# A change to a kernel

A Trainium2 kernel in raw Bass. Each change is traced through the code before it is run; then its result is given, and at the end why.

## The inputs

From the reference program:

~~~python
D_MODEL = 1024
BATCH = 1
SEQ = 256
DEPTH = 2
D_MIX = D_MODEL
MLA_HEADS = 8
NOPE_DIM = 64
ROPE_DIM = 32
V_DIM = 64
QK_DIM = NOPE_DIM + ROPE_DIM
Q_RANK = 256
KV_RANK = 128
MLA_WIDTH = MLA_HEADS * V_DIM
LRU_WIDTH = D_MIX - MLA_WIDTH
LRU_BLOCKS = 8
LRU_BLOCK = LRU_WIDTH // LRU_BLOCKS
CONV_WIDTH = 4
LRU_C = 8.0
IN_SPLITS = (Q_RANK, Q_RANK + KV_RANK, Q_RANK + KV_RANK + ROPE_DIM,
             Q_RANK + KV_RANK + ROPE_DIM + LRU_WIDTH)
IN_COLS = Q_RANK + KV_RANK + ROPE_DIM + 2 * LRU_WIDTH
D_FF = 2816
N_EXPERTS = 8
TOP_K = 2
D_FF_EXPERT = 3584
N_DENSE = (DEPTH + 1) // 2
N_MOE = DEPTH // 2
ROPE_THETA = 10000.0
Q_BLOCK = 128
EPS = 1e-6
kernel_name = "hymba_mla_rglru_moe_adaln_trunk"
~~~

The reference program's inputs, by name, type and shape:

~~~text
x: float32 [1, 256, 1024]
c: float32 [1, 1024]
positions: int32 [1, 256]
w_ada: float32 [2, 2, 1024, 3072]
b_ada: float32 [2, 2, 3072]
norm_gain: float32 [2, 2, 1024]
w_in: float32 [2, 1024, 1440]
latent_gain: float32 [2, 384]
w_q_up: float32 [2, 256, 768]
w_kv_up: float32 [2, 128, 1024]
q_gain: float32 [2, 96]
k_gain: float32 [2, 96]
conv_w: float32 [2, 4, 512]
conv_b: float32 [2, 512]
w_a: float32 [2, 8, 64, 64]
b_a: float32 [2, 512]
w_x: float32 [2, 8, 64, 64]
b_x: float32 [2, 512]
lru_lambda: float32 [2, 512]
out_gain: float32 [2, 1024]
w_out: float32 [2, 1024, 1024]
ffn_w_gate: float32 [1, 1024, 2816]
ffn_w_up: float32 [1, 1024, 2816]
ffn_w_down: float32 [1, 2816, 1024]
router_w: float32 [1, 1024, 8]
moe_w_gate: float32 [1, 8, 1024, 3584]
moe_w_up: float32 [1, 8, 1024, 3584]
moe_w_down: float32 [1, 8, 3584, 1024]
~~~

## The kernel

This version passes the check below. Parts that the changes do not touch are left out, as marked.

~~~python
from contextlib import ExitStack
import numpy as np
import concourse.bass as bass
from concourse import mybir
from concourse.alu_op_type import AluOpType as ALU
F32 = mybir.dt.float32
F32R = mybir.dt.float32r
I32 = mybir.dt.int32
U32 = mybir.dt.uint32
ACT = mybir.ActivationFunctionType
AX = mybir.AxisListType.X
P = 128
EPS = 1e-6
# ... lines 14 to 19 left out
SPLITS = 3
# ... lines 21 to 25 left out
def trunk(nc, x_in, c_in, pos_in, w_ada, b_ada, norm_gain, w_in, latent_gain, w_q_up, w_kv_up, q_gain, k_gain,
          conv_w, conv_b, w_a, b_a, w_x, b_x, lru_lambda, out_gain, w_out, ffn_gate, ffn_up, ffn_down,
          router_w, moe_gate, moe_up, moe_down, out):
    _, SEQ, D = x_in.shape
# ... lines 30 to 33 left out
    LRU = conv_w.shape[2]
    TAPS = conv_w.shape[1]
    QK = q_gain.shape[1]
    NOPE = 64
    ROPE = QK - NOPE
    HALF = ROPE // 2
    H = w_q_up.shape[2] // QK
    V = w_kv_up.shape[2] // H - NOPE
    RAW = Q_RANK + KV_RANK
    D_FF = ffn_gate.shape[2]
# ... lines 44 to 46 left out
    NT = SEQ // P
    KD = D // P
    LT = LRU // P
    FW = FT * P
    CHUNKS = D_FF // FW
    EW = EFT * P
# ... lines 53 to 57 left out
    with ExitStack() as ctx:
        def sb(name, cols, dt=F32):
# ... lines 60 to 65 left out
        def sem(name):
            if name not in sems:
                sems[name] = ctx.enter_context(nc.semaphore(name))
            return sems[name]
        ps = ctx.enter_context(nc.psum_tensor("ps", [P, 8, 512], F32))
        PIECE = KD * EW
        HALFP = PIECE // 2
        arena = sb("arena", SLOTS * PIECE)
        CELL = 3 * D
        CELLS = SLOTS * PIECE // CELL
        WORK0 = 3
        work = arena[:, WORK0 * CELL:CELLS * CELL]
        x = sb("x", NT * D)[:, :].rearrange("p (t d) -> p t d", t=NT)
        hT, hTr = (v[:, :].rearrange("p (k n) -> p k n", k=KD) for v in two_views("hT", KD * SEQ))
        F, Fr = two_views("F", 3724)
        ident = sb("ident", P)
# ... lines 82 to 84 left out
        ones = sb("ones", P)
        zero = sb("zero", 2)
        iota = sb("iota", SEQ)
        colA = sb("colA", 126)
        colB = sb("colB", 96)
        adav = sb("adav", 4 * 24)[:, :].rearrange("p (a n) -> p a n", a=4)
        adaA = sb("adaA", 4 * KD)[:, :].rearrange("p (a n) -> p a n", a=4)
        cact = sb("cact", KD)
        hb = sb("hb", 16)
        m2ls = sb("m2ls", 2 * LT)
        st = sb("st", 48)
        rs = sb("rs", 48)
        mx = sb("mx", 2 * H)
        den = sb("den", 2 * H)
        mark = sb("mark", 16)
# ... lines 100 to 106 left out
        def part(buf, at, *dims):
            n = int(np.prod(dims))
            v = buf[:, at:at + n]
            if len(dims) == 1:
                return v
            names = "abcd"[:len(dims)]
            return v.rearrange(f"p ({' '.join(names)}) -> p {' '.join(names)}",
                               **{k: d for k, d in zip(names[1:], dims[1:])})
        xn = part(F, 0, NT, D)
# ... lines 116 to 124 left out
        tri = part(F, 3596, P)
        lq = part(arena, CELLS * CELL, LT, SEQ)
        wq = part(work, 0, 2, H * QK)
# ... lines 128 to 134 stand in the diff
        v_sb = part(work, 8704, NT, H * V)
        s1 = part(work, 9728, H, SEQ)
        s0 = part(work, 11776, H, P)
        sq = part(work, 9728, NT, 1280)
# ... lines 139 to 151 stand in the diff
        rowsC = part(work, 5 * P, QK)
        f_tg = part(F, 0, FT * SEQ)
        f_hid = part(F, FT * SEQ, FT * SEQ)
# ... lines 155 to 170 left out
        gacc = lq.rearrange("p i n -> p (i n)")
# ... lines 172 to 179 left out
        C0, NG, OG, LG, CW, CB, BA, BX, LM = 0, 8, 40, 56, 62, 94, 102, 110, 118
        SPLIT0, TOKENS = CELLS, CELLS + 2 * SPLITS * HALFP // CELL
        def place(cell, cols):
            if cell < CELLS:
                return arena[:, cell * CELL:cell * CELL + cols]
            if cell < TOKENS:
                return split[:, (cell - SPLIT0) * CELL:(cell - SPLIT0) * CELL + cols]
            return tokens[:, 0:cols]
        units = [("g", 0), ("u", 0)]
        for c in range(1, CHUNKS):
            units += [("g", c), ("u", c), ("d", c - 1)]
        units.append(("d", CHUNKS - 1))
# ... lines 192 to 237 stand in the diff
            pieces += [("g", c), ("u", c), ("d", c - 1)]
        pieces.append(("d", ECHUNKS - 1))
        NP = len(pieces)
# ... lines 241 to 247 stand in the diff
            if kind in n_dma:
                total[cell] = total.get(cell, 0) + 16 * n_dma[kind]
                landed[kind, a, i] = (cell, total[cell])
        for kind, a, i, cell, _ in late:
# ... lines 252 to 254 left out
        def fill_sem(cell):
            return sem("small_in" if cell is None else f"place{cell}_in")
        def late_sem(cell):
            return sem(f"late{cell}_in")
        def wait_fill(eng, kind, a, i):
            cell, value = landed[kind, a, i]
            eng.wait_ge(late_sem(cell) if (kind, a) == ("ada", 2) else fill_sem(cell), value)
# ... lines 262 to 267 stand in the diff
                    w_ada[0, a, k0 * P:(k0 + n) * P, 2 * D:].rearrange("(k p) n -> p k n", p=P))
        def unit(kind, c):
            at = (WORK0 + 2 * (c % 3)) * CELL + "gud".index(kind) * HALFP
# ... lines 271 to 278 left out
        def piece_half(j):
            j = j % HP
            at = piece_slot(j // 2) * PIECE + (j % 2) * HALFP
            return arena[:, at:at + HALFP]
        def bank2(b, n=2):
            return ps[:, b:b + n, :].rearrange("p b n -> p (b n)")
        up_done = {c: 2 * pieces.index(("u", c)) + 1 for c in range(ECHUNKS)}
        turn_after = {up_done[c] + (2 if c < ECHUNKS - 1 else 1): c for c in range(ECHUNKS)}
        GATHER_AFTER = up_done[ECHUNKS - 1]
# ... lines 288 to 293 stand in the diff
            sp.dma_start(x[:, :, :], x_in[0].rearrange("(t p) d -> p t d", p=P)).then_inc(sem("x_in"), 16)
            def piece(i, e):
                kind, c = pieces[i]
                at = piece_slot(i) * PIECE
                es = bass.ds(e, 1)
                if kind == "d":
                    src = moe_down[0, es, c * EW:(c + 1) * EW, :].rearrange("e (f p) n -> p (e f) n", p=P)
                    dst = part(arena, at, EFT, D)
                else:
                    w = moe_gate if kind == "g" else moe_up
                    src = w[0, es, :, c * EW:(c + 1) * EW].rearrange("e (k p) f -> p (e k) f", p=P)
                    dst = part(arena, at, KD, EW)
                sp.dma_start(dst, src).then_inc(sem(f"piece{piece_slot(i)}_in"), 16)
            for n, (kind, a, i, cell, waits) in enumerate(fills):
# ... lines 308 to 314 left out
                if kind == "ffn":
                    f = slice(i * FW, (i + 1) * FW)
                    for u, src, dims in (("g", ffn_gate[0][:, f].rearrange("(k p) f -> p k f", p=P), (KD, FW)),
                                         ("u", ffn_up[0][:, f].rearrange("(k p) f -> p k f", p=P), (KD, FW)),
                                         ("d", ffn_down[0][f, :].rearrange("(f p) n -> p f n", p=P), (FT, D))):
                        sp.dma_start(part(unit(u, i), 0, *dims), src).then_inc(sem(f"ffn_{u}{i % 3}_in"), 16)
                    continue
                s = fill_sem(cell)
                if kind == "ada":
                    w = ada_cols(a)
                    sp.dma_start(place(cell, w), w_ada[a // 2, a % 2, i * P:(i + 1) * P, 0:w]).then_inc(s, 16)
# ... lines 326 to 331 stand in the diff
                        .then_inc(s, 16)
                elif kind == "wout":
# ... lines 334 to 337 left out
                else:
                    sp.dma_start(wq, w_q_up[a].rearrange("(k p) n -> p k n", p=P)).then_inc(s, 16)
                    sp.dma_start(wkv, w_kv_up[a]).then_inc(s, 16)
# ... lines 341 to 387 left out
                    pool.wait_ge(sem("f_lo"), 3 * CHUNKS)
# ... lines 389 to 398 left out
                g.memset(mark[:, 0:1], 0.0).then_inc(sem("wbd_zero"), 1)
# ... lines 400 to 415 left out
        def _(pe):
            mm = nc.tensor.matmul
            tr = nc.tensor.transpose
            def ada_rows(k):
                w = place(wait_fill(pe, "ada", 0, k), 2 * D)
# ... lines 421 to 423 left out
                last.then_inc(sem("ada_row"), 1)
# ... lines 425 to 428 left out
            def ada_reduce(acc, n, bank, last_step):
                pe.wait_ge(sem("ada_step"), last_step)
                for j in range(n):
# ... lines 432 to 449 stand in the diff
                                  ident[:, :])
                last.then_inc(sem("res_ps"), 1)
            def mixer(l):
# ... lines 453 to 461 left out
                    row_columns(rowbuf, 6).then_inc(sem("ada_red"), 1)
                h_ready(2 * l)
                parts = []
# ... lines 465 to 469 left out
                def recurrent(which, k):
                    b0 = (6, 0)[which]
# ... lines 472 to 477 left out
                for i in range(4):
                    parts.append(part(place(wait_fill(pe, "win", l, i), 2 * IN_COLS), 0, 2, IN_COLS))
# ... lines 480 to 485 left out
                    for k in pair:
                        last = recurrent(0, k)
# ... lines 488 to 493 stand in the diff
                                          cn[:, t, c * P:(c + 1) * P], ident[:, :])
# ... lines 495 to 500 stand in the diff
                for t, (bq, bk) in enumerate(((4, 2), (6, 0))):
                    if t == 1:
# ... lines 503 to 567 left out
                last.then_inc(sem("o_ps"), 1)
# ... lines 569 to 575 left out
                for half in range(2):
# ... lines 577 to 579 left out
                    for h in range(4 * half, 4 * half + 4):
                        for kt in range(NT):
# ... lines 582 to 614 stand in the diff
                    mm(out_, h, xl, start=False, stop=False, skip_group_check=True)
                    return mm(out_, lo, xh, start=False, stop=last_, skip_group_check=True)
                for n, (kind, c) in enumerate(units):
# ... lines 618 to 624 stand in the diff
                        for f in range(FT):
                            fs = slice(f * SEQ, (f + 1) * SEQ)
# ... lines 627 to 630 left out
                        last.then_inc(sem("f_wused"), 1)
# ... lines 632 to 634 left out
                    for f in range(FT):
                        for k in range(KD):
                            if n == 0 and f == 0 and k % 4 == 0:
                                pe.wait_ge(sem("hl"), k // 4 + 1)
                            last = triple(ps[:, 2 * (c % 2) + (kind == "u"), f * SEQ:(f + 1) * SEQ],
# ... lines 640 to 649 stand in the diff
                for t in range(NT):
                    for k in range(KD):
# ... lines 652 to 740 left out
                    last.then_inc(sem("w_used"), 1)
# ... lines 742 to 768 left out
        def _(act):
# ... lines 770 to 793 left out
            A(m2ls[:, :], m2ls[:, :], ACT.Exp, scale=-1.0).then_inc(sem("a_set"), 1)
# ... lines 795 to 797 left out
            A(identr[:, :], ident[:, :], ACT.Copy).then_inc(sem("a_set"), 1)
            A(maskr, mask, ACT.Copy).then_inc(sem("a_set"), 1)
            roots = [0]
            def root(n, at=0):
                roots[0] += 1
                act.wait_ge(sem("ms"), roots[0])
                A(rs[:, at:at + n], st[:, at:at + n], ACT.Sqrt).then_inc(sem("root"), 1)
# ... lines 805 to 815 stand in the diff
                if meanwhile:
# ... lines 817 to 828 stand in the diff
                last.then_inc(sem("yg_a"), 1)
            def mixer(l):
                norm(2 * l)
                for t in range(NT):
                    act.wait_ge(sem("cn"), 2 * l + t + 1)
                    for i, (a, b) in enumerate(((0, Q_RANK), (Q_RANK, RAW), (RAW, LAT))):
                        last = A(sq[:, t, a:b], cn[:, t, a:b], ACT.Square, scale=float((b - a) ** -0.5),
                                 accum_out=st[:, 32 + 3 * t + i:33 + 3 * t + i])
# ... lines 837 to 839 left out
                act.wait_ge(sem("rec_ps"), 2 * l + 1)
                A(xp[:, :, TAPS - 1:], bank2(6).rearrange("p (i n) -> p i n", i=LT), ACT.Copy).then_inc(sem("xp"), 1)
                act.wait_ge(sem("xp"), l + 1)
                for i in range(LT):
                    last = A(lx[:, i, :], xp[:, i, 0:SEQ], ACT.Identity, bias=colA[:, CB + 4 * l + i:CB + 4 * l + i + 1],
                             scale=colA[:, CW + 16 * l + i:CW + 16 * l + i + 1])
                last.then_inc(sem("tap0"), 1)
                act.wait_ge(sem("rec_ps"), 2 * l + 2)
# ... lines 848 to 884 left out
                def exps(n, buf, b0, keys, at, heads):
                    act.wait_ge(sem("nmax"), 3 * l + n + 1)
                    per = 512 // keys
                    for h in heads:
                        src = ps[:, b0 + (h - heads[0]) // per, (h % per) * keys:(h % per + 1) * keys]
                        last = A(buf[:, h, :], src, ACT.Exp, bias=mx[:, at + h:at + h + 1], scale=SCALE,
                                 accum_out=den[:, at + h:at + h + 1])
# ... lines 892 to 905 left out
                A(PT[:, 0, :, :].rearrange("p h n -> p (h n)"), bank2(4), ACT.Copy).then_inc(sem("pT_a"), 1)
                exps(1, s1, 6, SEQ, 0, list(range(0, 4)))
                exps(2, s1, 0, SEQ, 0, list(range(4, 8)))
                act.wait_ge(sem("pT_ps"), 3 * l + 3)
                A(PT[:, 1, 4:8, :].rearrange("p h n -> p (h n)"), ps[:, 6, :], ACT.Copy).then_inc(sem("pT_a"), 1)
# ... lines 911 to 934 stand in the diff
                    act.wait_ge(sem(f"ffn_{kind}{c % 3}_in"), 16 * (c // 3 + 1))
                    if n >= SPLITS:
                        act.wait_ge(sem("f_wused"), n - SPLITS + 1)
                    A(wh[:, n % SPLITS, :], unit(kind, c), ACT.Copy).then_inc(sem("f_hi"), 1)
# ... lines 939 to 947 left out
                        act.wait_ge(sem("f_wused"), n + 1)
# ... lines 949 to 953 left out
                act.wait_ge(sem("f_wused"), len(units))
# ... lines 955 to 972 left out
                act.wait_ge(sem("w_used"), p * HP + j + 1)
# ... lines 974 to 987 left out
                        act.wait_ge(sem("w_used"), p * HP + j + 1 + SPLITS)
# ... lines 989 to 1003 left out
        def _(dve):
            v = nc.vector
            chain = [0]
            def link(ins):
                chain[0] += 1
                ins.then_inc(sem("dve"), 1)
                dve.wait_ge(sem("dve"), chain[0])
            roots = [0]
            def steps(kind, a, ks):
                for k in ks:
                    n = step[kind, a, k]
                    if kind == "ada":
                        w = place(wait_fill(dve, "ada", a, k), ada_cols(a))
                        acc = place(landed["ada", a, 0][0], ada_cols(a))
                    else:
                        if a == 0:
                            dve.wait_ge(sem("gate_in"), 16 * len(GATE[0]))
                        else:
                            dve.wait_ge(sem("late_gate_in"), 16 * len(GATE[1]))
                        k0, _, cell, at = [g for g in GATE[a] if g[0] <= k][-1]
                        w = place(cell, CELL)[:, at + (k - k0) * D:at + (k - k0 + 1) * D]
                        acc = gacc
                    if k == 0:
                        ins = v.tensor_scalar(acc, w, cact[:, 0:1], None, ALU.mult)
                    else:
                        ins = v.scalar_tensor_tensor(out=acc, in0=w, scalar=cact[:, k:k + 1], in1=acc, op0=ALU.mult,
# ... lines 1030 to 1048 stand in the diff
            v.tensor_copy(gainc[0:QK, 0:4], ps[0:QK, 0, 224:228])
            v.tensor_copy(colB[:, :], ps[:, 0, P:P + 96]).then_inc(sem("cols_in"), 1)
            dve.wait_ge(sem("cols_in"), 1)
# ... lines 1052 to 1056 left out
            v.tensor_copy(mark[:, 4:5], cact[:, 0:1]).then_inc(sem("setup"), 1)
            dve.wait_ge(sem("g0"), 5)
            v.tensor_copy(cpad[:, :, 31], cact[:, :]).then_inc(sem("cpad"), 1)
# ... lines 1060 to 1062 left out
            for i in range(4):
# ... lines 1064 to 1077 left out
                if i == 1:
# ... lines 1079 to 1095 left out
                        link(v.tensor_scalar(ang[:, j, :, :], ang[:, j, :, :], -3.1415925, 3.1415925, ALU.max, ALU.min))
                    v.tensor_copy(mark[:, 5:6], cact[:, 0:1]).then_inc(sem("ang"), 1)
                if i == 2:
# ... lines 1099 to 1138 stand in the diff
                for j in range(KD // 2, KD):
# ... lines 1140 to 1152 stand in the diff
                for i in range(2):
                    g1, g2 = (gains[:, 2 * l + i:2 * l + i + 1, a:a + HALF].broadcast_to([P, NT, HALF])
                              for a in (0, HALF))
# ... lines 1156 to 1166 left out
            def mixer(l):
                norm(2 * l)
                if l == 0:
# ... lines 1170 to 1176 stand in the diff
                    dve.wait_ge(sem("lat_ps"), 2 * l + t + 1)
                    v.tensor_copy(cn[:, t, :], ps[:, 4 + t, 0:LAT]).then_inc(sem("cn"), 1)
                dve.wait_ge(sem("cn"), 2 * l + 2)
# ... lines 1180 to 1186 left out
                v.tensor_scalar(st[:, 40:46], lat, EPS, None, ALU.add).then_inc(sem("ms"), 1)
                dve.wait_ge(sem("root"), roots[0])
# ... lines 1189 to 1226 left out
                    last.then_inc(sem("ms"), 1)
                    roots[0] += 1
                    dve.wait_ge(sem("root"), roots[0])
# ... lines 1230 to 1258 left out
                dve.wait_ge(sem("lt"), 2 * l + 2)
                link(v.scalar_tensor_tensor(out=lq2, in0=la, scalar=1.0, in1=lr, op0=ALU.add, op1=ALU.mult))
# ... lines 1261 to 1317 stand in the diff
                    v.tensor_tensor(wl[:, n % SPLITS, :], unit(*units[n]), wh[:, n % SPLITS, :].bitcast(F32),
                                    ALU.subtract).then_inc(sem("f_lo"), 1)
# ... lines 1320 to 1328 left out
                for n, (kind, c) in enumerate(units):
# ... lines 1330 to 1342 left out
                        steps("gate", 1, range(3 * c, min(3 * c + 3, KD)))
                    if kind == "d" and 1 <= c < 1 + KD:
                        steps("ada", 2, (c - 1,))
                gate_value(1)
# ... lines 1347 to 1352 stand in the diff
                    last = v.tensor_scalar(gate_cols[:, j, :], ones[:, :], adav[:, 3, 16 + j:17 + j], None, ALU.mult)
                last.then_inc(sem("gate_cols"), 1)
# ... lines 1355 to 1481 left out
                        dve.wait_ge(sem("w_used"), (p + 1) * HP + SPLITS)
# ... lines 1483 to 1493 left out
def kernel(**inputs):
# ... lines 1495 to 1498 left out
    for name in _INS:
        a = np.ascontiguousarray(inputs[name])
        arrays[f"in_{name}"] = a
        args.append(nc.dram_tensor(f"in_{name}", a.shape, mybir.dt.from_np(a.dtype), kind="ExternalInput").ap())
    shape = arrays["in_x"].shape
    args.append(nc.dram_tensor("out_x", shape, F32, kind="ExternalOutput").ap())
# ... lines 1505 to 1507 left out
~~~

## The check

Each version is built for the chip and then run in the instruction-level simulator with its race detector on. The run must end, and the outputs must be finite and agree with the reference within bounds. A version can fail by a data race, a semaphore race, a deadlock, NaN or inf, wrong values, a read of memory that it has not written, or a refusal by the build. The simulator fills memory that was never written with NaN and refuses most reads of bytes that still belong to an earlier tile.

## Change 1, to the kernel above

~~~diff
--- before.py
+++ after.py
@@ -128,7 +128,6 @@
         wkv = part(work, 1536, H * (NOPE + V))
         wbd = part(work, 2560, 2, LT, P)
         kT = part(work, 3584, H, SEQ)
-        mT = part(work, 3584, KD, SEQ)
         qn = part(work, 5632, NT, H, QK)
         kn = part(work, 7168, NT, H, QK)
         PT = part(work, 5632, NT + 1, H, P)
@@ -139,13 +138,14 @@
         rope_tmp = part(work, 12288, 2, H, ROPE)
         cn = part(work, 12800, NT, LAT)
         osb = part(F, 1792, NT, H, V)
-        rbc = part(work, 9728, SEQ)
+        yx = part(F, 1792, 2, 512)
         lx = part(work, 13632, LT, SEQ)
         la = part(work, 14656, LT, SEQ)
         li = part(work, 15680, LT, SEQ)
         lr = part(work, 16704, LT, SEQ)
         lq2 = part(work, 0, LT, SEQ)
         qT = hT
+        mT = hT
         ygT = hT
         rowsA = part(work, 0, P)
         rowsB = part(work, P, P)
@@ -192,46 +192,48 @@
         SS0 = (0, 1, 2, TOKENS, 5, 6, 7, 8)
         fills = [("ada", 0, k, c, []) for k, c in enumerate(SS0)]
         fills += [("win", 0, i, SPLIT0 + i, []) for i in range(4)]
+        fills += [("gate", 0, i, None, [("ada_row", 6)] if i == 3 else []) for i in range(5)]
+        fills += [("bias", 0, 0, None, [])]
         fills += [("small", 0, 0, None, [("wbd_zero", 1)])]
-        fills += [("gate", 0, i, None, []) for i in range(4)]
         fills += [("ada", 1, k, c, w) for k, (c, w) in enumerate((
-            (TOKENS, [("ada_row", 4)]), (0, []), (1, []), (2, []), (0, [("ada_step", 2)]), (1, [("ada_step", 3)]),
-            (2, [("ada_step", 4)])))]
-        fills += [("gate", 0, i, None, [("ada_step", i + 1)]) for i in (4, 5)]
-        fills += [("ada", 1, 7, 12, [("rec_ps", 2)])]
+            (TOKENS, []), (0, []), (1, []), (2, []), (12, [("rec_ps", 2)])))]
         fills += [("wout", 0, i, SPLIT0 + i, []) for i in range(3)]
-        GATE = (((0, 1, 0, 2 * D), (1, 1, 1, 2 * D), (2, 1, 2, 2 * D), (3, 1, TOKENS, 2 * D), (4, 2, 0, 0), (6, 2, 1, 0)),
+        fills += [("ada", 1, k, c, w) for k, c, w in (
+            (5, 0, [("ada_step", 8 + 2)]), (6, 1, [("ada_step", 8 + 3)]), (7, 2, [("ada_step", 8 + 4)]))]
+        GATE = (((0, 1, 1, 2 * D), (1, 1, 2, 2 * D), (2, 1, TOKENS, 2 * D), (3, 3, 5, 0), (6, 2, 6, 0)),
                 ((0, 3, 1, 0), (3, 3, 2, 0), (6, 2, 0, 0)))
-        STEPS = [("ada", 1, k) for k in range(KD)] + [("gate", 0, k) for k in range(KD)]
+        STEPS = [("gate", 0, k) for k in range(KD)] + [("ada", 1, k) for k in range(KD)]
         STEPS += [("gate", 1, k) for k in range(KD)] + [("ada", 2, k) for k in range(KD)]
         STEPS += [("ada", 3, k) for k in range(KD)]
         step = {name: n + 1 for n, name in enumerate(STEPS)}
-        late = [("gate", 1, i, None, [("ada_step", step["gate", 0, KD - 1]), ("ada_red", 2)] if i == 0 else [])
+        late = [("gate", 1, i, None, [("ada_step", step["ada", 1, KD - 1])] if i == 0 else [])
                 for i in range(3)]
         late += [("ada", 2, k, (0, 1, 2, 1, 2, 1, 2, 1)[k],
                   [("ada_step", step["gate", 1, KD - 1] if k == 0 else step["gate", 1, 5] if k < 3 else
                     step["ada", 2, k - 2])]) for k in range(KD)]
         ffn = [("ffn", 0, c, WORK0 + 2 * (c % 3),
-                [("f_lo", units.index(("d", c - 3)) + 1) if c >= 3 else ("wout_done", 1)]) for c in range(CHUNKS)]
+                [("f_lo", units.index(("d", c - 3)) + 1)] if c >= 3 else
+                ([("o_ps", 2), ("rec", 1)], [], [("wout_done", 5)])[c]) for c in range(CHUNKS)]
         fills += ffn
         last_unit2 = units.index(("d", 8)) + 1
         fills += [
             ("win", 1, 1, 7, [("f_lo", last_unit2)]),
             ("win", 1, 3, 8, []),
-            ("small", 1, 0, None, [("wbd_zero", 2)]),
             ("win", 1, 2, 2, [("ada_step", step["ada", 2, 6])]),
             ("win", 1, 0, 1, [("ada_step", step["ada", 2, 7])]),
-            ("ada", 3, 0, TOKENS, [("f_wused", 3 * CHUNKS)]),
-            ("ada", 3, 1, 12, []),
-            ("ada", 3, 2, 5, []),
-            ("ada", 3, 3, 6, []),
-            ("ada", 3, 4, 0, [("ada_red", 5)]),
+            ("bias", 2, 0, None, [("f_wused", 3 * CHUNKS)]),
+            ("ada", 3, 0, TOKENS, []),
+            ("ada", 3, 2, 12, []),
+            ("ada", 3, 3, 5, []),
+            ("ada", 3, 4, 6, []),
+            ("ada", 3, 1, 0, [("grow_ps", 2)]),
+            ("small", 1, 0, None, [("wbd_zero", 2)]),
+            ("ada", 3, 5, 0, [("ada_step", step["ada", 3, 1])]),
+            ("ada", 3, 6, 12, [("ada_step", step["ada", 3, 2])]),
+            ("ada", 3, 7, 5, [("ada_step", step["ada", 3, 3])]),
             ("wout", 1, 0, 9, []),
             ("wout", 1, 1, 10, []),
             ("wout", 1, 2, 11, []),
-            ("ada", 3, 5, 12, [("ada_step", step["ada", 3, 1])]),
-            ("ada", 3, 6, 5, [("ada_step", step["ada", 3, 2])]),
-            ("ada", 3, 7, 6, [("ada_step", step["ada", 3, 3])]),
         ]
         pieces = [("g", 0), ("u", 0)]
         for c in range(1, ECHUNKS):
@@ -241,7 +243,7 @@
         HP = 2 * NP
         assert NP % SLOTS == 0 and HP % SPLITS == 0
         for i in range(SLOTS):
-            fills.append(("moe", 0, i, None, {0: [("rec_ps", 4)], 2: [("rec", 2)], 3: [("wout_done", 2)]}.get(i, [])))
+            fills.append(("moe", 0, i, None, {0: [("rec_ps", 4)], 2: [("rec", 2)], 3: [("o_ps", 4)], 5: [("wout_done", 13)]}.get(i, [])))
         n_dma = {"ada": 1, "win": 1, "wout": 1, "small": 6}
         landed, total = {}, {}
         for kind, a, i, cell, _ in fills:
@@ -262,6 +264,8 @@
             return cell
         def ada_cols(a):
             return 2 * D if a < 2 else 3 * D
+        def gate_home(a):
+            return place(0, CELL)[:, 2 * D:] if a == 0 else place(11, CELL)[:, 2 * D:]
         def gate_piece(a, i):
             k0, n, cell, at = GATE[a][i]
             return (part(place(cell, CELL)[:, at:at + n * D], 0, n, D),
@@ -288,6 +292,7 @@
         SWT_AFTER = SPLIT_H_AFTER = GATHER_AFTER + 2
         assert (ECHUNKS - 1) % 2 == 0
         silu_after = {j: c for c, j in up_done.items()}
+        rec_ms = (7, 16)
         block = ctx.enter_context(nc.Block())
         @block.sync
         def _(sp):
@@ -326,6 +331,9 @@
                 elif kind == "gate":
                     dst, src = gate_piece(a, i)
                     sp.dma_start(dst, src).then_inc(sem("gate_in"), 16)
+                elif kind == "bias":
+                    sp.dma_start(gate_home(a), b_ada[a // 2, a % 2, 2 * D:].unsqueeze(0).broadcast_to([P, D]))\
+                        .then_inc(sem("bias_in"), 16)
                 elif kind == "win":
                     sp.dma_start(part(place(cell, 2 * IN_COLS), 0, 2, IN_COLS),
                                  w_in[a, i * 2 * P:(i + 1) * 2 * P, :].rearrange("(k p) n -> p k n", p=P))\
@@ -432,18 +440,25 @@
                     last = mm(ps[:, bank, j:j + 96], acc[:, j * P:(j + 1) * P], ones[:, 0:96],
                               start=True, stop=True)
                 last.then_inc(sem("ada_red"), 1)
-            def norm_transposes(n):
-                pe.wait_ge(sem("xn"), n + 1)
-                for j in range(KD):
-                    for t in range(NT):
-                        last = tr(ps[:, j // 2, (j % 2) * SEQ + t * P:(j % 2) * SEQ + (t + 1) * P],
+            def norm_transposes(n, meanwhile=None):
+                b0 = 4 * (n % 2)
+                for t in range(NT):
+                    pe.wait_ge(sem("xn"), 2 * n + t + 1)
+                    for j in range(KD):
+                        last = tr(ps[:, b0 + j // 2, (j % 2) * SEQ + t * P:(j % 2) * SEQ + (t + 1) * P],
                                   xn[:, t, j * P:(j + 1) * P], ident[:, :])
+                    if t == 0 and meanwhile:
+                        meanwhile()
                 last.then_inc(sem("xT_ps"), 1)
+            def gate_row_sums(acc, bank):
+                for half in range(2):
+                    last = mm(ps[:, bank + half, :], ones[:, :], acc[:, 512 * half:512 * half + 512], start=True, stop=True)
+                last.then_inc(sem("grow_ps"), 1)
             def h_ready(n):
                 pe.wait_ge(sem("hT_act"), n + 1)
                 pe.wait_ge(sem("hT_dve"), n + 1)
             def residual_transposes(n):
-                pe.wait_ge(sem("yg"), n + 1)
+                pe.wait_ge(sem("yg"), 1)
                 for t in range(NT):
                     for j in range(KD):
                         last = tr(ps[:, 2 * t + j // 4, (j % 4) * P:(j % 4 + 1) * P], ygT[:, j, t * P:(t + 1) * P],
@@ -488,6 +503,8 @@
                     if i == 3:
                         last.then_inc(sem("rec_ps"), 1)
                         pe.wait_ge(sem("cn"), 2 * l + 2)
+                        if l == 0:
+                            pe.wait_ge(sem("gate_ok"), 1)
                         for c in range(3):
                             for t in range(NT):
                                 last = tr(ps[:, 2 + c // 2, (c % 2) * SEQ + t * P:(c % 2) * SEQ + (t + 1) * P],
@@ -495,6 +512,9 @@
                         last.then_inc(sem("cT_ps"), 1)
                     for k in pair:
                         last = recurrent(1, k)
+                    if l == 0 and i == 2:
+                        pe.wait_ge(sem("ada_step"), step["gate", 0, KD - 1])
+                        gate_row_sums(gacc, 2)
                 last.then_inc(sem("rec_ps"), 1)
                 pe.wait_ge(sem("cT"), l + 1)
                 wait_fill(pe, "small", l, 0)
@@ -582,33 +602,38 @@
                             last = mm(ps[:, 3, h * V:(h + 1) * V], PT[:, 1 + kt, h, :], v_sb[:, kt, h * V:(h + 1) * V],
                                       start=(kt == 0), stop=(kt == NT - 1))
                 last.then_inc(sem("o_ps"), 1)
-                pe.wait_ge(sem("recsq"), l + 1)
-                pe.wait_ge(sem("o_sb"), 2 * l + 1)
-                for i in range(LT):
-                    last = mm(ps[:, 2, 0:SEQ], ones[:, :], la[:, i, :], start=(i == 0), stop=(i == LT - 1))
-                last.then_inc(sem("rss_ps"), 1)
-                pe.wait_ge(sem("on"), l + 1)
+                pe.wait_ge(sem("o_sb"), 2 * l + 2)
                 for i in range(LT):
                     for t in range(NT):
                         last = tr(ps[:, i // 2, (i % 2) * SEQ + t * P:(i % 2) * SEQ + (t + 1) * P],
                                   osb[:, t, 2 * i:2 * i + 2, :].rearrange("p a b -> p (a b)"), ident[:, :])
                 last.then_inc(sem("onT_ps"), 1)
-                if l == 1:
-                    ada_reduce(place(landed["ada", 3, 0][0], 3 * D), 3 * KD, 3, step["ada", 3, KD - 1])
-                pe.wait_ge(sem("mT"), l + 1)
                 parts = [part(place(wait_fill(pe, "wout", l, i), 3 * D), 0, 3, D) for i in range(3)]
-                for j in range(KD):
-                    for k in range(KD):
-                        last = mm(ps[:, 4 + j // 2, (j % 2) * SEQ:(j % 2 + 1) * SEQ],
-                                  parts[k // 3][:, k % 3, j * P:(j + 1) * P], mT[:, k, :],
-                                  start=(k == 0), stop=(k == KD - 1))
-                    if l == 0 and j == 5:
-                        ada_reduce(place(TOKENS, 3 * D), 2 * KD, 3, step["ada", 1, KD - 1])
-                        ada_reduce(gacc, KD, 2, step["gate", 0, KD - 1])
-                last.then_inc(sem("wout_done"), 1)
-                residual_transposes(2 * l)
+                def project(t, half, k0, bank):
+                    for k in range(k0, k0 + LT):
+                        last = mm(ps[:, bank, :], mT[:, k, t * P:(t + 1) * P],
+                                  parts[k // 3][:, k % 3, half * 512:(half + 1) * 512], start=(k == k0),
+                                  stop=(k == k0 + LT - 1))
+                    last.then_inc(sem("wout_done"), 1)
+                pe.wait_ge(sem("mT_a"), 2 * l + 1)
+                pe.wait_ge(sem("mT_d"), l + 1)
+                for t in range(NT):
+                    for half in range(2):
+                        project(t, half, 0, 4 + 2 * t + half)
+                pe.wait_ge(sem("recsq"), l + 1)
+                for t in range(NT):
+                    for i in range(LT):
+                        last = mm(ps[:, 3, t:t + 1], la[:, i, t * P:(t + 1) * P], ones[:, 0:1],
+                                  start=(i == 0), stop=(i == LT - 1))
+                last.then_inc(sem("rss_ps"), 1)
+                pe.wait_ge(sem("mT_a"), 2 * l + 2)
+                for t in range(NT):
+                    for half in range(2):
+                        if t == 1 and half == 1:
+                            pe.wait_ge(sem("ms"), rec_ms[l])
+                        project(t, half, LT, 2 * t + half)
             def dense():
-                norm_transposes(1)
+                norm_transposes(1, lambda: ada_reduce(place(TOKENS, 3 * D), 2 * KD, 0, step["ada", 1, KD - 1]))
                 def triple(out_, w, xh, xl, first, last_):
                     h, lo = (s[:, w[0], w[1]:w[1] + P] for s in (wh, wl))
                     mm(out_, h, xh, start=first, stop=False, skip_group_check=True)
@@ -618,7 +643,7 @@
                     if n == len(units) - 1:
                         pe.wait_ge(sem("f_hid"), c + 1)
                         ada_reduce(gacc, KD, 2, step["gate", 1, KD - 1])
-                        ada_reduce(place(landed["ada", 2, 0][0], 3 * D), 3 * KD, 3, step["ada", 2, KD - 1])
+                        ada_reduce(place(0, 3 * D), 2 * KD, 3, step["ada", 2, KD - 1])
                     pe.wait_ge(sem("f_lo"), n + 1)
                     if kind == "d":
                         pe.wait_ge(sem("fl"), c + 1)
@@ -640,10 +665,13 @@
                                           (n % SPLITS, k * FW + f * P), hh[:, k, :], hl[:, k, :], k == 0, k == KD - 1)
                     last.then_inc(sem("f_wused"), 1)
                 residual_transposes(1)
+                gate_row_sums(place(0, CELL)[:, 2 * D:], 4)
             def experts():
-                for i in range(SPLITS):
-                    mm(ps[:, 7, 0:1], ident[:, :], zero[:, 0:1], start=True, stop=True).then_inc(sem("w_used"), 1)
-                norm_transposes(3)
+                def behind_first_tile():
+                    for i in range(SPLITS):
+                        mm(ps[:, 0, 0:1], ident[:, :], zero[:, 0:1], start=True, stop=True).then_inc(sem("w_used"), 1)
+                    ada_reduce(place(TOKENS, 3 * D), 3 * KD, 1, step["ada", 3, KD - 1])
+                norm_transposes(3, behind_first_tile)
                 h_ready(3)
                 pe.wait_ge(sem("consts"), 4)
                 pe.wait_ge(sem("rw_in"), 16)
@@ -805,11 +833,11 @@
             def norm(n, meanwhile=None):
                 if n == 0:
                     act.wait_ge(sem("x_in"), 16)
-                else:
-                    act.wait_ge(sem("x_new"), n)
-                for t in range(NT):
+                for t in range(NT):
+                    if n:
+                        act.wait_ge(sem("x_new"), 2 * (n - 1) + t + 1)
                     A(xn[:, t, :], x[:, t, :], ACT.Square, accum_out=st[:, t:t + 1]).then_inc(sem("ss_n"), 1)
-                root(NT)
+                    root(1, t)
                 if n == 0:
                     act.wait_ge(sem("ada_row"), KD)
                     A(rowbuf, ps[:, 7, :], ACT.Copy).then_inc(sem("row_sb"), 1)
@@ -817,12 +845,13 @@
                     meanwhile()
                 act.wait_ge(sem("xT_ps"), n + 1)
                 act.wait_ge(sem("mod"), n + 1)
+                b0 = 4 * (n % 2)
                 for j in range(KD // 2):
-                    last = A(hT[:, j, :], ps[:, j // 2, (j % 2) * SEQ:(j % 2 + 1) * SEQ], ACT.Identity,
+                    last = A(hT[:, j, :], ps[:, b0 + j // 2, (j % 2) * SEQ:(j % 2 + 1) * SEQ], ACT.Identity,
                              bias=adav[:, n, j:j + 1], scale=adaA[:, n, j:j + 1])
                 last.then_inc(sem("hT_act"), 1)
             def gate_evac(n):
-                act.wait_ge(sem("gate_ok"), n + 1)
+                act.wait_ge(sem("gate_ok"), 2)
                 for j in range(KD // 2):
                     last = A(ygT[:, j, :], ps[:, 4 + j // 2, (j % 2) * SEQ:(j % 2 + 1) * SEQ], ACT.Copy,
                              scale=adav[:, n, 16 + j:17 + j])
@@ -911,24 +940,22 @@
                 act.wait_ge(sem("lq_free"), l + 1)
                 act.wait_ge(sem("lt"), 2 * l + 2)
                 A(lq, la, ACT.Sqrt).then_inc(sem("lroot"), 1)
-                act.wait_ge(sem("rec"), l + 1)
-                A(la, lx, ACT.Square).then_inc(sem("recsq"), 1)
-                act.wait_ge(sem("o_sb"), 2 * l + 2)
-                for t in range(NT):
-                    last = A(PT[:, t, 0:H // 2, :].rearrange("p h n -> p (h n)"),
-                             osb[:, t, :, :].rearrange("p h n -> p (h n)"), ACT.Square,
-                             accum_out=st[:, t:t + 1])
-                last.then_inc(sem("ss_o"), 1)
-                root(NT)
-                act.wait_ge(sem("rbc_ms"), l + 1)
-                A(rbc, rbc, ACT.Sqrt).then_inc(sem("rbc_root"), 1)
                 act.wait_ge(sem("onT_ps"), l + 1)
                 for i in range(2):
                     last = A(mT[:, i, :], ps[:, 0, i * SEQ:(i + 1) * SEQ], ACT.Copy,
                              scale=colA[:, OG + 8 * l + i:OG + 8 * l + i + 1])
                 last.then_inc(sem("mT_a"), 1)
-                act.wait_ge(sem("wout_done"), l + 1)
-                gate_evac(2 * l)
+                for t in range(NT):
+                    A(part(work, (12800, 16704)[t], H * V), osb[:, t, :, :].rearrange("p h n -> p (h n)"), ACT.Square,
+                      accum_out=st[:, t:t + 1]).then_inc(sem("ss_o"), 1)
+                root(NT)
+                act.wait_ge(sem("rec"), l + 1)
+                for i in range(LT):
+                    last = A(mT[:, LT + i, :], lx[:, i, :], ACT.Copy,
+                             scale=colA[:, OG + 8 * l + LT + i:OG + 8 * l + LT + i + 1])
+                last.then_inc(sem("mT_a"), 1)
+                A(la, lx, ACT.Square).then_inc(sem("recsq"), 1)
+                root(NT, 4)
             def dense():
                 def high(n):
                     kind, c = units[n]
@@ -1030,19 +1057,18 @@
                                                      op1=ALU.add)
                     ins.then_inc(sem("ada_step"), 1)
                     dve.wait_ge(sem("ada_step"), n)
-            def rstd(n, inv):
+            def rstd(n, inv, at=0, src=None):
                 roots[0] += 1
-                v.tensor_scalar(st[:, 0:n], st[:, 0:n], inv, EPS, ALU.mult, ALU.add).then_inc(sem("ms"), 1)
+                v.tensor_scalar(st[:, at:at + n], st[:, at:at + n] if src is None else src, inv, EPS, ALU.mult, ALU.add)\
+                    .then_inc(sem("ms"), 1)
                 dve.wait_ge(sem("root"), roots[0])
-                link(v.reciprocal(rs[:, 0:n], rs[:, 0:n]))
-            def normalise(n):
-                dve.wait_ge(sem("ss_n"), 2 * (n + 1))
-                rstd(NT, 1.0 / D)
+                link(v.reciprocal(rs[:, at:at + n], rs[:, at:at + n]))
+            def normalise(n, t):
+                dve.wait_ge(sem("ss_n"), 2 * n + t + 1)
+                rstd(1, 1.0 / D, t)
                 if n == 0:
                     dve.wait_ge(sem("x_in"), 16)
-                for t in range(NT):
-                    last = v.tensor_scalar(xn[:, t, :], x[:, t, :], rs[:, t:t + 1], None, ALU.mult)
-                last.then_inc(sem("xn"), 1)
+                v.tensor_scalar(xn[:, t, :], x[:, t, :], rs[:, t:t + 1], None, ALU.mult).then_inc(sem("xn"), 1)
             dve.wait_ge(sem("cols_ps"), 1)
             dve.wait_ge(sem("g0"), 5)
             v.tensor_copy(colA[:, :], ps[:, 0, 0:126])
@@ -1099,40 +1125,42 @@
                     dve.wait_ge(sem("a_set"), 4)
                     v.tensor_copy(mark[:, 6:7], cact[:, 0:1]).then_inc(sem("setup"), 1)
                 if i == 3:
-                    normalise(0)
+                    normalise(0, 0)
+                    normalise(0, 1)
             def modulation(a):
-                dve.wait_ge(sem("ada_red"), (1, 2, 5, 6)[a])
+                dve.wait_ge(sem("ada_red"), (1, 2, 4, 5)[a])
                 if a == 0:
                     link(v.tensor_tensor(adav[:, 0, 0:16].rearrange("p (r i) -> p r i", r=4),
                                          ps[:, 6, 0:32].rearrange("p (i r) -> p r i", i=4)[:, 0:4, :],
                                          colB[:, 0:16].rearrange("p (r i) -> p r i", r=4), ALU.add))
                 else:
-                    n = ada_cols(a) // P
-                    last = v.tensor_tensor(adav[:, a, 0:n], ps[:, 3, 0:n], colB[:, 24 * a:24 * a + n], ALU.add)
-                    if a == 2:
-                        last.then_inc(sem("gate_ok"), 1)
-                        dve.wait_ge(sem("gate_ok"), 3)
-                    else:
-                        link(last)
+                    n = 3 * KD if a == 3 else 2 * KD
+                    link(v.tensor_tensor(adav[:, a, 0:n], ps[:, (0, 0, 3, 1)[a], 0:n], colB[:, 24 * a:24 * a + n], ALU.add))
                 v.scalar_tensor_tensor(out=adaA[:, a, :], in0=adav[:, a, 8:16], scalar=1.0,
                                        in1=colA[:, NG + 8 * a:NG + 8 * a + 8], op0=ALU.add, op1=ALU.mult)\
                     .then_inc(sem("mod"), 1)
             def gate_value(a):
-                dve.wait_ge(sem("ada_red"), 3 + a)
+                dve.wait_ge(sem("ada_red"), 3)
                 v.tensor_tensor(adav[:, a, 16:24], ps[:, 2, 0:KD], colB[:, 24 * a + 16:24 * a + 24], ALU.add)\
                     .then_inc(sem("gate_ok"), 1)
-                dve.wait_ge(sem("gate_ok"), a + 1)
+                dve.wait_ge(sem("gate_ok"), 2)
+            def gate_broadcast(a, bank):
+                dve.wait_ge(sem("grow_ps"), a // 2 + 1)
+                dve.wait_ge(sem("bias_in"), 16 * (a // 2 + 1))
+                v.tensor_tensor(gate_home(a), bank2(bank), gate_home(a), ALU.add).then_inc(sem("gate_ok"), 1)
             def norm(n, meanwhile=None):
-                if n:
-                    normalise(n)
-                if n == 0:
-                    modulation(0)
+                if n == 2:
+                    normalise(2, 0)
+                    normalise(2, 1)
+                if n in (0, 1, 3):
+                    modulation(n)
                 if meanwhile:
                     meanwhile()
                 dve.wait_ge(sem("xT_ps"), n + 1)
                 dve.wait_ge(sem("mod"), n + 1)
+                b0 = 4 * (n % 2)
                 for j in range(KD // 2, KD):
-                    last = v.tensor_scalar(hT[:, j, :], ps[:, j // 2, (j % 2) * SEQ:(j % 2 + 1) * SEQ],
+                    last = v.tensor_scalar(hT[:, j, :], ps[:, b0 + j // 2, (j % 2) * SEQ:(j % 2 + 1) * SEQ],
                                            adaA[:, n, j:j + 1], adav[:, n, j:j + 1], ALU.mult, ALU.add)
                 last.then_inc(sem("hT_dve"), 1)
             def residual(n):
@@ -1140,13 +1168,12 @@
                     last = v.tensor_scalar(ygT[:, j, :], ps[:, 4 + j // 2, (j % 2) * SEQ:(j % 2 + 1) * SEQ],
                                            adav[:, n, 16 + j:17 + j], None, ALU.mult)
                 link(last)
-                dve.wait_ge(sem("yg_a"), n + 1)
+                dve.wait_ge(sem("yg_a"), 1)
                 v.tensor_copy(mark[:, 7:8], cact[:, 0:1]).then_inc(sem("yg"), 1)
-                dve.wait_ge(sem("res_ps"), n + 1)
-                for t in range(NT):
-                    last = v.tensor_tensor(x[:, t, :], x[:, t, :], bank2(2 * t), ALU.add)
-                last.then_inc(sem("x_new"), 1)
-                dve.wait_ge(sem("x_new"), n + 1)
+                dve.wait_ge(sem("res_ps"), 1)
+                for t in range(NT):
+                    v.tensor_tensor(x[:, t, :], x[:, t, :], bank2(2 * t), ALU.add).then_inc(sem("x_new"), 1)
+                dve.wait_ge(sem("x_new"), 2 * n + 2)
             def bc(col, n):
                 return col.unsqueeze(2).broadcast_to([P, col.shape[1], n])
             def rope_tables(l):
@@ -1170,7 +1197,9 @@
                     dve.wait_ge(sem("gains_in"), 64)
                 rope_tables(l)
                 if l == 0:
-                    steps("ada", 1, range(6))
+                    steps("gate", 0, range(KD))
+                    steps("ada", 1, range(3))
+                    gate_broadcast(0, 2)
                 else:
                     steps("ada", 3, range(KD))
                 for t in range(NT):
@@ -1261,57 +1290,67 @@
                 link(v.scalar_tensor_tensor(out=lr, in0=lq2, scalar=-2.0, in1=lr, op0=ALU.add, op1=ALU.mult))
                 dve.wait_ge(sem("rg"), 2 * l + 2)
                 link(v.scalar_tensor_tensor(out=li, in0=li, scalar=1.0, in1=lx, op0=ALU.add, op1=ALU.mult))
+                if l == 0:
+                    steps("ada", 1, (3,))
                 dve.wait_ge(sem("pT_ps"), 3 * l + 2)
                 v.tensor_copy(PT[:, 1:3, 0:4, :], ps[:, 4:6, :].rearrange("p b (h n) -> p b h n", h=4))\
                     .then_inc(sem("pT_d"), 1)
                 dve.wait_ge(sem("pT_ps"), 3 * l + 3)
                 v.tensor_copy(PT[:, 2, 4:8, :].rearrange("p h n -> p (h n)"), ps[:, 7, :]).then_inc(sem("pT_d"), 1)
-                link(v.tensor_tensor(li, li, lr, ALU.mult))
+                dve.wait_ge(sem("p"), 3 * l + 3)
+                v.tensor_tensor(li, li, lr, ALU.mult)
+                link(v.reciprocal(den[:, :], den[:, :]))
+                def heads_out(t):
+                    dve.wait_ge(sem("o_ps"), 2 * l + t + 1)
+                    v.tensor_tensor(osb[:, t, :, :], ps[:, 2 + t, :].rearrange("p (h n) -> p h n", h=H),
+                                    bc(den[:, (1 - t) * H:(2 - t) * H], V), ALU.mult).then_inc(sem("o_sb"), 1)
+                heads_out(0)
                 dve.wait_ge(sem("lroot"), l + 1)
-                link(v.tensor_scalar(la, lr, -2.0, -1.0, ALU.mult, ALU.add))
+                v.tensor_scalar(la, lr, -2.0, -1.0, ALU.mult, ALU.add)
                 link(v.tensor_tensor(li, li, lq, ALU.mult))
+                heads_out(1)
                 for i in range(LT):
+                    if i == 2:
+                        dve.wait_ge(sem("onT_ps"), l + 1)
+                        for c in range(2, LT):
+                            last = v.tensor_scalar(mT[:, c, :], ps[:, 1, (c - 2) * SEQ:(c - 1) * SEQ],
+                                                   colA[:, OG + 8 * l + c:OG + 8 * l + c + 1], None, ALU.mult)
+                        last.then_inc(sem("mT_d"), 1)
                     last = v.tensor_tensor_scan(lq[:, i, :], la[:, i, :], li[:, i, :], 0.0, ALU.mult, ALU.add)
                 link(last)
                 v.scalar_tensor_tensor(out=lx, in0=lq, scalar=-0.5, in1=gr, op0=ALU.mult, op1=ALU.mult)\
                     .then_inc(sem("rec"), 1)
-                dve.wait_ge(sem("p"), 3 * l + 3)
-                link(v.reciprocal(den[:, :], den[:, :]))
-                for t in range(NT):
-                    dve.wait_ge(sem("o_ps"), 2 * l + t + 1)
-                    v.tensor_tensor(osb[:, t, :, :], ps[:, 2 + t, :].rearrange("p (h n) -> p h n", h=H),
-                                    bc(den[:, (1 - t) * H:(2 - t) * H], V), ALU.mult).then_inc(sem("o_sb"), 1)
-                dve.wait_ge(sem("o_sb"), 2 * l + 2)
-                dve.wait_ge(sem("ss_o"), l + 1)
+                def update(t, half, n, scale):
+                    bank = (4 + 2 * t + half, 2 * t + half)[n]
+                    cols = slice(512 * half, 512 * half + 512)
+                    dve.wait_ge(sem("wout_done"), 8 * l + 4 * n + 2 * t + half + 1)
+                    link(v.scalar_tensor_tensor(out=yx[:, half, :], in0=ps[:, bank, :], scalar=scale,
+                                                in1=gate_home(2 * l)[:, cols], op0=ALU.mult, op1=ALU.mult))
+                    ins = v.tensor_tensor(x[:, t, cols], x[:, t, cols], yx[:, half, :], ALU.add)
+                    if n and half:
+                        ins.then_inc(sem("x_new"), 1)
+                    else:
+                        link(ins)
+                dve.wait_ge(sem("ss_o"), 2 * l + 2)
                 rstd(NT, 1.0 / (H * V))
-                for t in range(NT):
-                    o = osb[:, t, :, :].rearrange("p h n -> p (h n)")
-                    last = v.tensor_scalar(o, o, rs[:, t:t + 1], None, ALU.mult)
-                last.then_inc(sem("on"), 1)
+                if l == 0:
+                    steps("ada", 1, (4,))
+                for t in range(NT):
+                    for half in range(2):
+                        update(t, half, 0, rs[:, t:t + 1])
+                    if l == 0:
+                        steps("ada", 1, (5 + t,))
                 dve.wait_ge(sem("rss_ps"), l + 1)
-                v.tensor_scalar(rbc, ps[:, 2, 0:SEQ], 1.0 / LRU, EPS, ALU.mult, ALU.add).then_inc(sem("rbc_ms"), 1)
-                dve.wait_ge(sem("rbc_root"), l + 1)
-                link(v.reciprocal(rbc, rbc))
-                for i in range(LT):
-                    v.scalar_tensor_tensor(out=mT[:, LT + i, :], in0=lx[:, i, :],
-                                           scalar=colA[:, OG + 8 * l + LT + i:OG + 8 * l + LT + i + 1], in1=rbc,
-                                           op0=ALU.mult, op1=ALU.mult)
-                dve.wait_ge(sem("onT_ps"), l + 1)
-                for i in range(2, LT):
-                    last = v.tensor_scalar(mT[:, i, :], ps[:, 1, (i - 2) * SEQ:(i - 1) * SEQ],
-                                           colA[:, OG + 8 * l + i:OG + 8 * l + i + 1], None, ALU.mult)
-                link(last)
-                dve.wait_ge(sem("mT_a"), l + 1)
-                v.tensor_copy(mark[:, 9:10], cact[:, 0:1]).then_inc(sem("mT"), 1)
+                rstd(NT, 1.0 / LRU, 4, ps[:, 3, 0:NT])
+                assert rec_ms[l] == roots[0]
                 if l == 0:
-                    steps("ada", 1, (6, 7))
-                    steps("gate", 0, range(KD))
-                    modulation(1)
-                    gate_value(0)
-                else:
-                    modulation(3)
-                dve.wait_ge(sem("wout_done"), l + 1)
-                residual(2 * l)
+                    steps("ada", 1, (7,))
+                update(0, 0, 1, rs[:, 4:5])
+                update(0, 1, 1, rs[:, 4:5])
+                update(1, 0, 1, rs[:, 5:6])
+                normalise(2 * l + 1, 0)
+                update(1, 1, 1, rs[:, 5:6])
+                normalise(2 * l + 1, 1)
             def dense():
                 def low(n):
                     dve.wait_ge(sem("f_hi"), n + 1)
@@ -1347,6 +1386,7 @@
                 modulation(2)
                 dve.wait_ge(sem("f_wused"), len(units))
                 residual(1)
+                gate_broadcast(2, 4)
             def experts():
                 norm(3, lambda: low(0, 0))
                 for j in range(KD):
~~~

### Trace

1. Hunks in order.
- Views: `mT` moves from `work` 3584 to `hT`; `rbc` goes; `yx` is F 1792..2816, the bytes of `osb`.
- Fills: gate 0 is now five pieces (cells 1, 2, TOKENS, 5, 6), a `bias` kind is added, ada 1 and ada 3 are reordered, and the waits of ffn and moe change.
- SP: the bias broadcast DMA, counted by `bias_in`.
- PE: norm banks become `4 * (n % 2)`; `gate_row_sums`, `project` and `rss` in bank 3 are new; wout is split into two halves.
- ACT: per-tile roots, `mT` written in two parts, new square scratch at `work` 12800 and 16704.
- DVE: `rstd` offsets, `gate_broadcast`, `heads_out`, `update`, and per-tile `x_new` and `xn`.

2. Fills of gate 0. `SS0` puts ada 0 k=4 in cell 5 and k=5 in cell 6. Pieces 3 and 4 overwrite them behind `("ada_row", 6)`, so both rows have been used. Pieces 0..2 lie at `2 * D`, past the 2D columns of ada 0 and ada 1. The bias lies in cell 0 from 2D, which no gate 0 piece uses. `gate_in` reaches 80 = 16*5. Cells 5 and 6 are `work` 6144..11264 here, under `qn`, `v_sb` and `sq`. `sq` needs `cn`, and DVE makes `cn` only after `steps("gate", 0, range(KD))`.

3. Could SP block for ever? `STEPS` numbers gate 0 as 1..8 and ada 1 as 9..16. The fill of k=5 into cell 0 waits for step 10, which is k=1, the previous tenant. k=6 in cell 1 waits for 11 (k=2), and k=7 in cell 2 waits for 12 (k=3). k=4 waits `rec_ps` 2 in cell 12, after win. DVE takes k=0..2 before `cn` and k=3 in the scan part, so no cycle forms. In layer 1, cell 0 holds k=1 and then 5, cell 12 holds 2 and then 6, cell 5 holds 3 and then 7, each behind the matching step.

4. Gate sums. PE at i=2 waits for step 8 and writes banks 2 and 3 (`gate_row_sums(gacc, 2)`). DVE reads them after `grow_ps` 1 and increments `gate_ok`. PE at i=3 waits `gate_ok` 1 before the cT transposes reuse banks 2 and 3. The order on DVE is gate steps, ada 0..2, broadcast, then `lat_ps`; PE's wait for `cn` comes after the sums. For a=2 the sums use banks 4 and 5 after `residual_transposes(1)`, which waited for `yg`, so the evacuation is over. Later writes there wait for `h_ready(2)`, behind DVE's broadcast.

5. Is `gate_home` overwritten while live? Home 0 is cell 0 from 2D. GATE[1]'s `(6, 2, 0, 0)` takes only 2D columns, and ada 2 k=0 waits for gate 1's last step, in dense. Home 2 is cell 11 from 2D. wout has eight row blocks, so its third piece needs two; the DMA's size is left out, but blocks 6 and 7 are all it can hold.

6. Counts of `ms`. Norm 0 gives 2. For `rec_ms` 7 the latent and q/k roots must give 3, then o is 6 and rec is 7. Norms 1 and 2 make 11, then 14, 15, 16. The build asserts this with `rec_ms[l] == roots[0]`. ACT's order is root(NT), root(NT,4), root(1,0), root(1,1), the same as DVE's.

7. The `mT` alias. `hT` is also `qT`. ACT writes `mT` 0..1 after `onT_ps`, and DVE writes 2..3 after the same wait; that increment follows all score matmuls on PE, which complete in program order by the Trainium skill's TensorE page. The first four `project` calls read k<4 behind `mT_a` 2l+1 and `mT_d`; the last four read k≥4 behind `mT_a` 2l+2. The next `hT` write waits `xT_ps`.

8. PSUM in the tail. First halves take banks 4..7. `rss` takes bank 3 after `o_sb` 2l+2. Second halves take 0..3: onT in 0 and 1 has been read (`mT_a`, `mT_d`), and bank 3 waits `ms` at `rec_ms[l]`, whose increment comes with DVE's read of `ps[:, 3, 0:NT]`. `wout_done` runs 1..8, and `update` waits 8l+4n+2t+half+1, in the same order. Norm 1 then transposes into 4..7 while DVE may still read bank 3 in `update(1, 1, 1)`; these are different banks. The reduction goes to bank 0, read by `update(0, 0, 1)` before `xn` 3. In norm 3 banks 0 and 1 are likewise free.

9. Overlap of `yx`, `osb` and `xn`. `yx` writes follow `ss_o` 2l+2 and `onT_ps`, so `osb` is dead. `xn[:, 1]` is F 1024..2048 and meets `yx` half 0 at 1792..2048. ACT's square into it waits for the second `x_new` of the tail, which comes from `update(1, 1, 1)`; half 0 was last read in the linked `update(1, 0, 1)`. This closes.

10. Could the experts' split weights overwrite home 2? PE raises `w_used` after tile 0 of norm 3, while DVE may still read cell 11 in `update(1, 1, 1)`. ACT, however, first passes `norm(3)`'s t=1 wait for `x_new` 6, the increment of that very update. DVE's own writes follow in its queue, behind the linked read.

11. Early fills. ffn 0 (`work` 0..6144) and ffn 1 (to 12288) wait `o_ps` 2 and `rec` 1: kT, PT, v_sb, s1 and `lq2` are used up, and the old scratch in PT and `rbc` are gone. ffn 2 waits `wout_done` 5, behind `recsq` and `mT_a`, which cover lx, la and both scratches. The moe slots 3 (`o_ps` 4) and 5 (`wout_done` 13) follow the same pattern. The 16704 scratch overwrites `lr`, last read before `heads_out(1)`, whose `o_sb` leads to `onT_ps`.

12. Counters. `ada_red` is raised in the order row, ada 1, gate 1, ada 2, ada 3, against (1, 2, 4, 5) and 3. `x_new` 1..6 fits 2(n-1)+t+1. `gate_ok` runs 1, 2, 3. `yg`, `yg_a` and `res_ps` now happen once, and their waits are 1.

13. Same-engine hazards. `la` is written without a link, but the linked `li` multiply stands between it and the scan. `li` times `lr` is followed by a linked reciprocal. `heads_out` now precedes the read of `gr`; the place of `gr` is left out, so whether F 1792 touches it cannot be settled here. Operands: `update` has one PSUM input, and the broadcast add has one.

14. Values. `mT` carries the gain, each half is scaled by its own token's rstd (1/(H*V), 1/LRU), then by the gate row plus bias. That equals the former normalise, project, gate order.

15. No fault stands in the printed lines. The riskiest new access is DVE's late read of home 2 in `update(1, 1, 1)` against the split writes, closed by the `link` around that read. The remaining doubt is the unseen place of `gr` and any unseen wait on renumbered counters. The forecast is a pass.

Verdict before the run: it passes the check (chance of passing: 77 in 100).

### Result

The version passed the check. It also gave the right result on a Trainium2 chip.

## Why change 1 passed

A near version failed with a data race:

~~~text
PsumBankConflict: PSUM bank conflict (core 0): DVE READ(ps) and the earlier PE WRITE(ps) both use PSUM bank 4, partitions 0-31, and nothing orders them: the earlier instruction is PE instruction #1989 and engine DVE is only synchronized with PE instructions through #1987.
Prior Instruction I-2604 :  PE Matmult out=[dt.float32@ps_set+2048:[[4096, 128], [1, 416]]] in=[dt.float32@arena_set+4512:[[28672, 128], [1, 416]], dt.float32@hT_set+256:[[2048, 128], [1, 128]]] start_tensor_calc=False stop_tensor_calc=False tile_size=(128, 128) tile_position=(0, 0) 
[cut]
~~~

From that version to this one:

~~~diff
--- before.py
+++ after.py
@@ -222,6 +222,6 @@
             ("win", 1, 2, 2, [("ada_step", step["ada", 2, 6])]),
             ("win", 1, 0, 1, [("ada_step", step["ada", 2, 7])]),
-            ("ada", 3, 0, TOKENS, [("f_wused", 3 * CHUNKS)]),
-            ("bias", 2, 0, None, []),
+            ("bias", 2, 0, None, [("f_wused", 3 * CHUNKS)]),
+            ("ada", 3, 0, TOKENS, []),
             ("ada", 3, 2, 12, []),
             ("ada", 3, 3, 5, []),
@@ -1202,5 +1202,4 @@
                     gate_broadcast(0, 2)
                 else:
-                    gate_broadcast(2, 4)
                     steps("ada", 3, range(KD))
                 for t in range(NT):
@@ -1388,4 +1387,5 @@
                 dve.wait_ge(sem("f_wused"), len(units))
                 residual(1)
+                gate_broadcast(2, 4)
             def experts():
                 norm(3, lambda: low(0, 0))
~~~

The place most easily broken is PSUM banks 4 and 5 between the layer 1 gate sums and the layer 1 latent matmuls. `gate_row_sums(place(0, CELL)[:, 2 * D:], 4)` fills them at the end of PE's `dense`, and `gate_broadcast(2, 4)` reads them on DVE. Here that call stands after `residual(1)`, so DVE finishes it before `norm(2)` increments `hT_dve`. PE enters the latent matmuls only past `h_ready(2)`, which waits for `hT_dve`. The norm 2 transposes in between use banks 0 to 3.

In the near version the call stood after `rope_tables(l)` in `mixer(1)`, behind that increment, so PE was already free. Its message names a DVE read of `ps` bank 4 and a PE write with `hT_set` as an operand and 416 columns, which is Q_RANK + KV_RANK + ROPE_DIM, at `ps_set+2048`, which is 4 × 512. DVE was synchronized only through PE #1987, and the write was #1989. The DVE instruction is not printed; the broadcast add is the likely one.

The deciding rule, two engines on one bank and quadrant without an order, comes from the Trainium skill's PSUM page and the message. Moving the bias fill does not create this order; the moved call does.

The trace in hindsight. The forecast was right. Step 4 decided it: "Later writes there wait for h_ready(2), behind DVE's broadcast" is exactly the order that the near version lacked. Recounted: steps 1..8 and 9..16, `ms` 7 and 16, `x_new` 1..6, and `wout_done` 8 per layer agree with the code.

Step 10 rests on left-out lines: ACT's `experts` is not printed, so "first passes `norm(3)`" is inferred. Step 3's "no cycle forms" also passes over `("wbd_zero", 2)`, whose Pool side is printed only in part. Step 11's "follow the same pattern" is asserted rather than traced. For the builds run, the result settles the place of `gr` and the renumbered counters. Step 15 ranked cell 11 above banks 4 and 5.

To carry over. When a PSUM result gets a new reader on another engine, find the semaphore that frees PE to write that bank again, and check that the read precedes, in the reader's own queue, its increment by a compute instruction, or one that the increment's engine waits for first.
